# A change to a kernel

A Trainium2 kernel in Tile. Each change is traced through the code before it is run; then its result is given, and at the end why.

## The inputs

From the reference program:

~~~python
D_MODEL = 1024
BATCH = 1
SEQ = 256
DEPTH = 2
CTX_LEN = 256
GRID_W = 64
DA_HEADS = 6
DA_DIM = 32
DA_VDIM = 2 * DA_DIM
MLA_HEADS = 6
MLA_NOPE = 64
MLA_ROPE = 32
MLA_VDIM = 64
MLA_Q_RANK = 256
MLA_KV_RANK = 128
RET_HEADS = 4
RET_DIM = 64
RET_CHUNK = 128
DA_WIDTH = DA_HEADS * DA_VDIM
MLA_WIDTH = MLA_HEADS * MLA_VDIM
RET_WIDTH = RET_HEADS * RET_DIM
MIX_WIDTH = DA_WIDTH + MLA_WIDTH + RET_WIDTH
IN_SPLIT_SIZES = (DA_HEADS * 2 * DA_DIM, DA_HEADS * 2 * DA_DIM, DA_HEADS * DA_VDIM,
                  MLA_Q_RANK, MLA_KV_RANK, MLA_ROPE,
                  RET_WIDTH, RET_WIDTH, RET_WIDTH, RET_WIDTH)
IN_COLS = sum(IN_SPLIT_SIZES)
ATTN_ROT_DIM = 32
ROPE_BASE = 10000.0
Q_BLOCK = 128
N_EXPERTS = 16
N_GROUPS = 4
EXPERTS_PER_GROUP = N_EXPERTS // N_GROUPS
TOPK_GROUP = 1
TOP_K = 2
D_EXPERT = 512
ROUTED_SCALE = 1.0
N_MOD = 6
ALPHA = (2 * DEPTH) ** 0.25
BETA = (8 * DEPTH) ** -0.25
LN_EPS = 1e-5
RMS_EPS = 1e-6
~~~

The reference program's inputs, by name, type and shape:

~~~text
x: float32 [1, 256, 1024]
c: float32 [1, 1024]
ctx: float32 [1, 256, 1024]
c_ctx: float32 [1024]
w_ada: float32 [2, 1024, 6144]
b_ada: float32 [2, 6144]
w_in: float32 [2, 1024, 2592]
da_lambda: float32 [2, 4, 32]
da_subln: float32 [2, 64]
mla_q_norm: float32 [2, 256]
mla_w_uq: float32 [2, 256, 576]
mla_kv_norm: float32 [2, 128]
mla_w_ukv: float32 [2, 128, 768]
ret_decay_f: float32 [2, 4]
ret_decay_b: float32 [2, 4]
w_out: float32 [2, 1024, 1024]
ln1_g: float32 [2, 1024]
ln1_b: float32 [2, 1024]
router_w: float32 [1024, 16]
router_b: float32 [16]
exp_w1: float32 [2, 16, 1024, 512]
exp_w3: float32 [2, 16, 1024, 512]
exp_w2: float32 [2, 16, 512, 1024]
ln2_g: float32 [2, 1024]
ln2_b: float32 [2, 1024]
~~~

## The kernel

This version passes the check below. Parts that the changes do not touch are left out, as marked.

~~~python
import math
from contextlib import ExitStack
import numpy as np
import concourse.bass as bass
import concourse.tile as tile
from concourse import mybir
F32 = mybir.dt.float32
F32R = mybir.dt.float32r
BF = mybir.dt.bfloat16
I32 = mybir.dt.int32
AF = mybir.ActivationFunctionType
ALU = mybir.AluOpType
AX = mybir.AxisListType
PS = bass.MemoryType.PSUM
DRAM = bass.MemoryType.DRAM
DEPTH = 2
ALPHA = float((2 * DEPTH) ** 0.25)
# ... lines 18 to 21 left out
BIG = 8192.0
# ... lines 23 to 36 left out
PLANS = ([_one(14), _one(15), _two(6, 13, 96), _one(0), _one(1), _two(7, 12, 96), _one(2), _two(8, 11, 64), _one(3),
          _two(9, 10, 64), _one(4), _one(5)],
         [_two(15, 14, 64), _two(0, 13, 96), _two(1, 12, 96)] + [_two(j - 1, 14 - j, 64) for j in range(3, 8)])
CST = {}
PRM = {}
BRO = {}
def _columns(table, parts):
    off = 0
    for name, n in parts:
        table[name] = (off, n)
        off += n
    return off
# ... lines 49 to 55 stand in the diff
NBRO = _columns(BRO, [("dec", 16), ("lam", 256), ("rb", 16)])
def _constants():
    f = np.float32
    t = np.zeros((128, NCST), f)
    def put(name, a):
        o, n = CST[name]
        t[:, o:o + n] = np.asarray(a, f).reshape(-1, n) if np.ndim(a) > 1 else a
    i = np.arange(128)
    put("ident", np.eye(128))
    put("dpos", np.maximum(i[None, :] - i[:, None], 0))
    put("dneg", np.maximum(i[:, None] - i[None, :], 0))
    put("cp1", np.tile(i + 1, (128, 1)))
    put("cm", np.tile(128 - i, (128, 1)))
    put("iota", np.tile(i, (128, 1)))
    put("blk", (i[:, None] // 64 == i[None, :] // 64) / 64.0)
    tok = np.arange(256)
    r, c = (tok // 64).astype(f), (tok % 64).astype(f)
    for rot, cn, sn in ((32, "C2d", "S2d"), (64, "C2r", "S2r")):
        n = rot // 4
        fr = (f(10000.0) ** (-np.arange(n, dtype=f) / f(n))).astype(f)
        ang = np.concatenate([r[:, None] * fr, c[:, None] * fr], -1).astype(f)
        cos = np.repeat(np.cos(ang), 2, axis=1)
        sin = np.stack([-np.sin(ang), np.sin(ang)], -1).reshape(256, rot)
        put(cn, cos.reshape(2, 128, rot).transpose(1, 0, 2).reshape(128, 2 * rot))
        put(sn, sin.reshape(2, 128, rot).transpose(1, 0, 2).reshape(128, 2 * rot))
    put("p", i[:, None])
    put("rp", 127 - i[:, None])
    put("eidx", np.tile(np.arange(16), (128, 1)))
    put("xdesc", np.tile(48 - np.arange(48), (128, 1)))
    put("half", np.repeat(np.eye(2), 64, axis=0) / 64.0)
    key = np.tile(15 - np.arange(16), (128, 1))
    key[:, 0], key[:, 1] = -16384, -32768
    put("keya", key)
    slots = np.array([s for plan in PLANS for s in sum(plan, [])])
    ranks, lows, caps = slots.T
# ... lines 91 to 96 stand in the diff
        self.nc, self.aps, self.widths = nc, aps, widths
        self.next = 0
        self.used = 0
        self.tiles = {}
        self.ring_of = {}
        self.rings = []
        self.known = len(aps)
        self.load_of = {}
        self.rooms = []
    def add_ring(self, pool, bufs, tag, limit, halves=False, most=None):
        self.rings.append({"pool": pool, "free": bufs, "bufs": bufs, "tag": tag, "limit": limit, "halves": halves})
        self.pump(most)
# ... lines 109 to 111 left out
    def drop_ring(self):
        r = self.rings.pop()
        assert r["free"] == r["bufs"], (r["free"], r["bufs"])
    def pump(self, most=None, after=None):
        end = min(len(self.aps), self.known) if most is None else min(len(self.aps), self.known, self.next + most)
        while self.next < end:
# ... lines 118 to 126 left out
            if r is None:
                t = self.rooms.pop(0)
                parts = [t[:, 0:1024], t[:, 1024:2048]]
            elif r["halves"]:
# ... lines 131 to 134 left out
            if after is not None:
                self.nc.scalar.copy(parts[0][:, 0:1], after)
            src = self.aps[n]
            if isinstance(src, tuple):
# ... lines 139 to 143 left out
                self.tiles[n] = parts
            else:
                self.tiles[n] = t[:, :self.widths[n]]
                load = self.nc.sync.dma_start(self.tiles[n], src() if callable(src) else src)
# ... lines 148 to 150 left out
    def take(self):
        n = self.used
        self.used += 1
        return self.tiles[n]
    def done(self, n=None):
        n = self.used - 1 if n is None else n
        self.tiles.pop(n)
        r = self.ring_of.pop(n)
# ... lines 159 to 161 left out
class Engine:
    def __init__(self, eng, total, key):
        self._eng, self._total, self._key = eng, total, key
    def __getattr__(self, name):
        f = getattr(self._eng, name)
        def call(*args, **kw):
            n = 0
            for a in list(args) + list(kw.values()):
                if isinstance(a, bass.AP) or hasattr(a, "shape"):
                    n = max(n, int(np.prod(a.shape[1:])))
# ... lines 172 to 174 left out
def build(tc, x_in, ctx_in, wada, win, wout, wexp, wqkv, rw, prm_in, bro_in, lnr, cst_in, out, dbg=None):
# ... lines 176 to 178 left out
    V, A = Engine(nc.vector, load, "V"), Engine(nc.scalar, load, "A")
    G, T, S = nc.gpsimd, nc.tensor, nc.sync
# ... lines 181 to 194 left out
        for n, (_, w) in enumerate(CHUNKS):
# ... lines 196 to 216 left out
    def want_exp(l):
        def by_columns(s, c, n):
            w = weights(l, s, c)
            def half():
# ... lines 221 to 269 left out
    ring = es.enter_context(tc.tile_pool(name="ring", bufs=1))
    hlp = es.enter_context(tc.tile_pool(name="hlp", bufs=4))
    ps = es.enter_context(tc.tile_pool(name="ps", bufs=2, space=PS))
    dr = es.enter_context(tc.tile_pool(name="dr", bufs=1, space=DRAM))
    RA, RB = 3, ((4, 3), (3, 6))
# ... lines 275 to 284 left out
    nc.scalar.dma_start(bro, bass.AP(tensor=bro_in.tensor, offset=bro_in.offset, ap=[[0, 128], [1, NBRO]]))
    def C(name):
        o, n = CST[name]
        return cst[:, o:o + n]
# ... lines 289 to 294 left out
    ident = C("ident")
# ... lines 296 to 305 left out
    def copy(out, in_, eng=None):
        if eng is None:
            n = int(np.prod(out.shape[1:]))
            eng = "A" if load["A"] + n / 1.2 + 170 < load["V"] + n / 0.96 + 70 else "V"
        if eng == "A":
            A.copy(out, in_)
        else:
            V.tensor_copy(out, in_)
# ... lines 314 to 321 left out
    def split(raw, n, pool=None, tags=("wh", "wl"), sub=None, high=None, into=None):
        h, lo = into() if into else ((pool or hlp).tile([128, 1024], F32R, tag=t, name=t) for t in tags)
        if high is None:
            A.copy(h[:, :n], raw)
# ... lines 326 to 329 left out
    def split_win(w, sub=(None, None), into=None, parts=((0, 1), (2, 3))):
        pieces = {}
        for half, qs in enumerate(parts):
            raw = ws.take()
            for n, q in enumerate(qs):
                pieces[q] = split(raw[:, 2 * n * w:2 * n * w + 2 * w], 2 * w, sub=sub[half], into=(into or {}).get(q))
            ws.done()
        return pieces
    def mm3(o, lh, ll, rh, rl, start, stop):
        T.matmul(o, lhsT=lh, rhs=rh, start=start, stop=False, skip_group_check=True)
        T.matmul(o, lhsT=lh, rhs=rl, start=False, stop=False, skip_group_check=True)
        T.matmul(o, lhsT=ll, rhs=rh, start=False, stop=stop, skip_group_check=True)
# ... lines 342 to 351 left out
    def scalars(pool):
# ... lines 353 to 357 left out
        V.tensor_scalar(tri_b, C("dpos"), 0.0, None, op0=ALU.is_gt)
# ... lines 359 to 365 left out
        V.tensor_scalar(ueq, t2, 1.0, None, op0=ALU.is_equal)
        V.scalar_tensor_tensor(t2, t2, -1.0, ueq, op0=ALU.add, op1=ALU.add)
# ... lines 368 to 372 left out
        V.tensor_scalar_min(tm, tm, 0.0)
        V.tensor_sub(lg, tm, t3)
        bl = B("lam").rearrange("p (l a b d) -> p l a b d", l=2, a=2, b=2)
        V.tensor_mul(lamv, bl[:, :, :, 0], bl[:, :, :, 1])
        V.reduce_sum(lams.rearrange("p (l a) -> p l a", l=2), lamv, axis=AX.X)
        A.activation(lams, lams, AF.Exp)
        for l in range(2):
            V.tensor_sub(nlam[:, l:l + 1], lams[:, 2 * l + 1:2 * l + 2], lams[:, 2 * l:2 * l + 1])
            V.tensor_scalar_add(nlam[:, l:l + 1], nlam[:, l:l + 1], -LAM_INIT[l])
            V.tensor_scalar_mul(gsub[:, l:l + 1], R("subln")[:, l:l + 1], 1.0 - LAM_INIT[l])
    modT = [cp.tile([128, 6, 8, 2], F32, name=f"modT{l}") for l in range(2)]
    hsc = cp.tile([128, 2, 8, 2], F32, name="hsc")
# ... lines 385 to 390 stand in the diff
            def run():
                if k == 0:
                    box["o"] = acc()
                w = ws.take()
                for c in range(4):
                    T.matmul(box["o"][32 * c:32 * c + 32, :], lhsT=sc32[:, k, :], rhs=w[:, 512 * c:512 * c + 512],
                             start=(k == 0), stop=(k == 7), skip_group_check=True)
                ws.done()
            return run
        def fin():
            rows = pool.tile([128, 512], F32, tag=tag, name="modrows", bufs=bufs)
            copy(rows, box["o"])
            tp = tpb()
            for q in range(4):
                T.transpose(tp[:, 128 * q:128 * q + 128], rows[:, 128 * q:128 * q + 128], ident)
            v = tp.rearrange("p (q c r) -> p q c r", q=4, c=4)
            for c2 in range(2):
                for c1 in range(2):
                    m = 2 * g + c2
                    b = R("bada")[:, 48 * l + 8 * m + 4 * c1:48 * l + 8 * m + 4 * c1 + 4]
                    V.tensor_tensor(modT[l][:, m, 4 * c1:4 * c1 + 4, :], v[:, :, 2 * c2 + c1, 0:2],
                                    b.unsqueeze(2).to_broadcast([128, 4, 2]), op=ALU.add)
# ... lines 413 to 416 left out
    def first_ada(g, pool):
        o = acc()
        for c in range(2):
            w = ws.take()
            for k in range(4):
                T.matmul(o[32 * k:32 * k + 32, :], lhsT=sc32[:, 4 * c + k, :], rhs=w[:, 512 * k:512 * k + 512],
                         start=(c == 0), stop=(c == 1), skip_group_check=True)
            ws.done()
        rows = pool.tile([128, 512], F32, tag="w5", name="modrows", bufs=3)
        copy(rows, o)
        tp = tpb()
        for q in range(4):
            T.transpose(tp[:, 128 * q:128 * q + 128], rows[:, 128 * q:128 * q + 128], ident)
        m = pool.tile([128, 4, 2], F32, tag="m4", name="m4", bufs=2)
        V.reduce_sum(m, tp.rearrange("p (q c r) -> p q r c", q=4, c=4)[:, :, 0:2, :], axis=AX.X)
        for n in range(2):
            V.tensor_tensor(hsc[:, 1 - n, 2 * g:2 * g + 2, :], m[:, 2 * n:2 * n + 2, :],
                            bias0[:, n, 2 * g:2 * g + 2].unsqueeze(2).to_broadcast([128, 2, 2]), op=ALU.add)
    def gains(name, l):
        return R(name).rearrange("p (l k) -> p l k", l=2)[:, l]
    def post_mods(l):
        m = modT[l]
        rt = cp.tile([128, 4, 2, 8], F32, tag="rt", name="rt")
        for s in range(2):
            V.tensor_copy(rt[:, 0, s, :], m[:, 2, :, s])
            V.tensor_copy(rt[:, 3, s, :], m[:, 5, :, s])
            V.scalar_tensor_tensor(rt[:, 1, s, :], m[:, 4, :, s], 1.0, gains("ln1g", l), op0=ALU.add, op1=ALU.mult)
            V.scalar_tensor_tensor(rt[:, 2, s, :], m[:, 4, :, s], 1.0, gains("ln1b", l), op0=ALU.add, op1=ALU.mult)
            V.tensor_add(rt[:, 2, s, :], rt[:, 2, s, :], m[:, 3, :, s])
        tp = tpb()
        T.transpose(tp[0:64, 0:128], rt.rearrange("p a s k -> p (a s k)"), ident)
        rr = cp.tile([64, 128], F32, tag="rr", name="rr")
        copy(rr, tp[0:64, 0:128])
        nc.scalar.dma_start(rowd[l], rr)
        rows_of[l], rt_of[l] = rr, rt
    def h_scales(l):
        m = modT[l]
        for s in range(2):
            V.scalar_tensor_tensor(hsc[:, 0, :, s], m[:, 1, :, s], 1.0, gains("ln2g", l - 1), op0=ALU.add, op1=ALU.mult)
            V.scalar_tensor_tensor(hsc[:, 1, :, s], m[:, 1, :, s], 1.0, gains("ln2b", l - 1), op0=ALU.add, op1=ALU.mult)
            V.tensor_add(hsc[:, 1, :, s], hsc[:, 1, :, s], m[:, 0, :, s])
    def row(dst, l, a, s):
        src = rowd[l][(a * 2 + s) * 8:(a * 2 + s) * 8 + 8, :]
        nc.scalar.dma_start(dst, bass.AP(tensor=src.tensor, offset=src.offset, ap=[[0, 128], [1, 1024]]))
    def spread(dst, src, q0, scale=1.0):
        K = src.shape[0]
        for n in range(2):
            tp = tpb()
            for k in range(4):
                q = q0 + 4 * n + k
                T.matmul(tp[:, 128 * k:128 * k + 128], lhsT=ident[0:K, q:q + 1].to_broadcast([K, 128]), rhs=src,
                         start=True, stop=True, skip_group_check=True)
            d = dst[:, 512 * n:512 * n + 512]
            if scale == 1.0:
                copy(d, tp)
            else:
                A.activation(d, tp, AF.Copy, scale=scale)
    def lnrow(dst, which, l, queue=None):
        src = lnr[which, l]
        (queue or nc.scalar).dma_start(dst, bass.AP(tensor=src.tensor, offset=src.offset, ap=[[0, 128], [1, 1024]]))
    class Norm:
        def __init__(self, pool, n, bufs=2):
# ... lines 479 to 482 left out
        def half(self, t, j, r):
# ... lines 484 to 541 left out
    def attention(l, mx, at, hH, hL, ready=(), head=None):
        last = l == DEPTH - 1
        NT = 2 if last else 4
        W = NT * 128
        tiles = range(NT)
# ... lines 547 to 586 left out
                KK = [hlp.tile([128, 2, 512], F32R, tag="wh", name="KK") for _ in range(2)]
# ... lines 588 to 668 left out
        def first_stacks():
            prepare, turn = stack_steps(0)
            n0 = len(turn)
            more = stack_steps(1)
# ... lines 673 to 870 left out
        dx = hlp.tile([128, 2, 512], F32, tag="wh", name="dx")
# ... lines 872 to 889 left out
        for dst, src, c0 in ((rkT, zkv, 0), (rqT, zqg, 0), (gT, zqg, 256)):
# ... lines 891 to 940 left out
        for p_ in range(2):
            o = acc()
            for i in tiles:
                oc = o[:, 128 * i:128 * i + 128]
# ... lines 945 to 1005 left out
    def second_norm(l, pool):
        xT, x2 = x1t["T"][:, 0], x1t["t"]
        g = pool.tile([128, 512], F32, tag="w5", name="g2", bufs=3)
        for n, name in enumerate(("ln2g", "ln2b")):
            V.tensor_copy(g[:, 8 * n:8 * n + 8], gains(name, l))
        for k in range(8):
            V.tensor_scalar(xT[:, k], xT[:, k], g[:, k:k + 1], g[:, 8 + k:9 + k], op0=ALU.mult, op1=ALU.add)
        for i in range(2):
            for n in range(2):
                tp = tpb()
                for k in range(4):
                    T.transpose(tp[:, 128 * k:128 * k + 128], xT[:, 4 * n + k, 128 * i:128 * i + 128], ident)
                copy(x2[:, i, 512 * n:512 * n + 512], tp)
    mixer = Mix(0)
    at_stack = ExitStack()
    at = at_stack.enter_context(tc.tile_pool(name="at0", bufs=1, side="right"))
# ... lines 1022 to 1041 left out
    for l in range(DEPTH):
        last = l == DEPTH - 1
        NT = 2 if last else 4
        W = NT * 128
        tiles = range(NT)
        ns = 1 if last else 2
# ... lines 1048 to 1052 left out
        mH, mL = mixer.pair("m", W)
        pieces = []
        def wout_half(pool, tags):
            for half in range(2):
                raw = ws.take()
                for q in range(2):
                    pieces.append(split(raw[:, 1024 * q:1024 * q + 1024], 1024, pool, tags, V if pool else G, high=None if pool else G))
                ws.done()
        wout_half(None, ("wh", "wl"))
        by_time = (0, 1, 2, 6, 7, 3, 4, 5)
        for b in by_time:
            copy(mH[:, b, :], mix[:, b, :])
            V.tensor_sub(low(mL, b)[:, 0], mix[:, b, :], mH[:, b, :].bitcast(F32))
        at_stack.close()
        hps = ExitStack()
# ... lines 1068 to 1074 stand in the diff
            A.copy(h, raw)
            c = 1024 - PF
            V.tensor_tensor(lo[:, :c], raw[:, :c], h[:, :c].bitcast(F32), op=ALU.subtract)
            G.tensor_tensor(lo[:, c:], raw[:, c:], h[:, c:].bitcast(F32), op=ALU.subtract)
            return h, lo
        def wsplits():
            raw = ws.take()
            r = [wsplit(raw[:, 1024 * q:1024 * q + 1024]) for q in range(2)]
            ws.done()
            return r
        first_splits = []
        lns = ExitStack()
        lnp = lns.enter_context(tc.tile_pool(name=f"lnp{l}", bufs=1))
        if last:
# ... lines 1089 to 1105 left out
        for s in range(ns):
            for a in range(2):
                G.tensor_tensor(rws[:, s, :, 16 * a:16 * a + 16], rwt, rt_of[l][:, 1 + a, s].unsqueeze(2).to_broadcast([128, 8, 16]),
                                op=ALU.mult)
            for k in range(8):
                T.matmul(tp[:, 32 * s:32 * s + 32], lhsT=one.to_broadcast([128, 128]), rhs=rws[:, s, k],
                         start=(k == 0), stop=(k == 7), skip_group_check=True)
# ... lines 1113 to 1117 left out
        for i in tiles:
# ... lines 1119 to 1122 left out
            h2 = h2a[:, i, :] if last else lnp.tile([128, 1024], F32, tag="h2", name="h2", bufs=2)
            xT = lnp.tile([128, 8, 128], F32, tag="xT", name="xT", bufs=2)
            halves = [slice(512 * n, 512 * n + 512) for n in range(2)]
# ... lines 1126 to 1134 left out
            if i == NT - 1:
                wos.close()
                if not last:
                    for _ in range(2):
                        first_splits += wsplits()
                mixer.stack.close()
                if not last:
# ... lines 1142 to 1148 left out
                ws.add_ring(ringb, RB[l][0], "w", marks[l], most=None if last else 3)
                if last:
                    ws.add_ring(hlp, 4, ("wh", "wl"), marks[l], True)
            for n, c in enumerate(halves):
                tn = lnp.tile([128, 512], F32, tag="tn", name="tn", bufs=3)
                V.tensor_mul(tn, os_[n], m2r[:, c])
                V.scalar_tensor_tensor(xn[:, c], xn[:, c], ALPHA, tn, op0=ALU.mult, op1=ALU.add)
                tp = tpb()
                for k in range(4):
                    T.transpose(tp[:, 128 * k:128 * k + 128], xn[:, 512 * n + 128 * k:512 * n + 128 * k + 128], ident)
                A.copy(xT[:, 4 * n:4 * n + 4, :], tp.rearrange("p (k t) -> p k t", t=128))
                for k in range(4 * n, 4 * n + 4):
                    T.matmul(lgt[:, 16 * i:16 * i + 16], lhsT=xT[:, k, :], rhs=rws[:, st, k, 0:16], start=(k == 0),
                             stop=(k == 7), skip_group_check=True)
                nrm.half(0, n, xn[:, c])
            _, rs, shift = nrm.finish(True)[0]
            off = lnp.tile([128, 16], F32, tag="off", name="off", bufs=2)
            V.scalar_tensor_tensor(off, csum[:, st, 0:16], shift, csum[:, st, 16:32], op0=ALU.mult, op1=ALU.add)
            V.scalar_tensor_tensor(lgs[:, i], lgt[:, 16 * i:16 * i + 16], rs, off, op0=ALU.mult, op1=ALU.add)
            if i == NT - 1:
                A.activation(tab, rs, AF.Sigmoid)
            def normalised(i=i, xn=xn, h2=h2, rs=rs, shift=shift, gpr=gpr, bpr=bpr):
                A.activation(xn, xn, AF.Identity, bias=shift, scale=rs)
                for c, eng in zip(halves, (V, G)):
# ... lines 1173 to 1180 left out
        rp_ = rbs.enter_context(tc.tile_pool(name=f"rt{l}", bufs=1, side="right"))
        def small(name, shape, dt=F32):
            return rp_.tile([128] + shape, dt, name=name)
# ... lines 1184 to 1205 left out
        V.tensor_tensor(hi, first, second, op=ALU.max)
        V.tensor_tensor(lo_, first, second, op=ALU.min)
# ... lines 1208 to 1214 left out
        V.tensor_tensor(g2, g2, g3, op=ALU.max)
# ... lines 1216 to 1235 left out
        V.tensor_tensor(gm, gm, gwin.unsqueeze(3).to_broadcast([128, NT, 2, 2]), op=ALU.mult)
# ... lines 1237 to 1247 left out
        ring2 = hps.enter_context(tc.tile_pool(name=f"ringc{l}", bufs=1))
        ws.add_ring(ring2, RB[l][1], "w", marks[l], most=None if last else 0)
        pp = acc()
        for i in tiles:
            T.matmul(pp[:, 16 * i:16 * i + 16], lhsT=tri_b, rhs=seb[:, i, :], start=True, stop=(i == 0),
                     skip_group_check=True)
            for j in range(i):
                T.matmul(pp[:, 16 * i:16 * i + 16], lhsT=ones_b, rhs=seb[:, j, :], start=False, stop=(j == i - 1),
                         skip_group_check=True)
# ... lines 1257 to 1268 left out
            V.tensor_tensor(t, p, bc("thr"), op=ALU.is_gt)
            V.tensor_tensor(t, t, bc("beyond"), op=ALU.mult)
# ... lines 1271 to 1274 left out
        V.scalar_tensor_tensor(key, pp[:, 16 * NT:16 * NT + 16], 16.0, C("keya"), op0=ALU.mult, op1=ALU.add)
# ... lines 1276 to 1279 left out
        V.tensor_tensor(s256, key.unsqueeze(1).to_broadcast(bc3), key.unsqueeze(2).to_broadcast(bc3), op=ALU.is_gt)
        V.reduce_sum(rank, s256, axis=AX.X)
        V.tensor_tensor(slot_of, rank.unsqueeze(1).to_broadcast(bc3), CL("srank").unsqueeze(2).to_broadcast(bc3),
                        op=ALU.is_equal)
# ... lines 1284 to 1290 left out
        _, regs = nc.values_load_multi_w_load_instructions(
# ... lines 1292 to 1298 left out
        posm = small("posm", [NT, 16])
# ... lines 1300 to 1303 left out
        ex = exs.enter_context(tc.tile_pool(name=f"ex{l}", bufs=1))
# ... lines 1305 to 1320 left out
        def next_beyond():
# ... lines 1322 to 1331 left out
            xb = small("xb", [1])
# ... lines 1333 to 1355 left out
        def beyond_products(xo, ei, yy, halves_of_tile):
# ... lines 1357 to 1360 left out
            for c in range(6):
# ... lines 1362 to 1377 left out
                if c >= 4:
                    for k in range(2):
                        kk = 2 * (c - 4) + k
                        for n in range(2):
                            T.matmul(yy[:, 512 * n:512 * n + 512], lhsT=xo[0][:, kk, :],
                                     rhs=wt[k][:, 512 * n:512 * n + 512], start=(kk == 0),
                                     stop=(kk == 3), skip_group_check=True)
        halves = [slice(512 * n, 512 * n + 512) for n in range(2)]
        plan = PLANS[l]
        NX = len(plan)
        Os, OTs, gms, xs_of, us, ys_of = {}, {}, {}, {}, {}, {}
# ... lines 1389 to 1393 left out
        def ones_at(t):
            Os[t] = []
            for i in tiles:
                O = rp_.tile([128, 128], F32, tag="O", name="O", bufs=2 * NT)
                for n, s in enumerate(slots_of(l, t)):
                    pos = (pos0 if s < 2 else posm)[:, i, s:s + 1]
                    if n == 0:
                        V.tensor_scalar(O, C("iota"), pos, None, op0=ALU.is_equal)
                    else:
                        V.scalar_tensor_tensor(O, C("iota"), pos, O, op0=ALU.is_equal, op1=ALU.add)
                Os[t].append(O)
        def sums_at(o, O, of):
            for i in tiles:
                T.matmul(o, lhsT=O[i], rhs=of(i), start=(i == 0), stop=(i == NT - 1), skip_group_check=True)
        def gates_at(t, O, o):
            ss = slots_of(l, t)
            w = len(ss)
            sums_at(o[:, 0:2 * w], O, lambda i: (first_two if ss[0] < 2 else gts)[:, i, ss[0]:ss[0] + w])
            def take(dst):
                for n, (_, p0, np_) in enumerate(plan[t]):
                    V.tensor_copy(dst[p0:p0 + np_], o[p0:p0 + np_, 2 * n:2 * n + 1])
            return take
        def transposed_ones(dst, O):
            tp = tpb()
            for i in tiles:
                T.transpose(tp[:, 128 * i:128 * i + 128], O[i], ident)
            copy(dst, tp[:, 0:W])
        def mm6(ops, start, stop, order):
            same = ops[0][0] is ops[1][0]
            for j, ps_ in enumerate(order):
                for n, (o, lh, ll, rh, rl) in enumerate(ops):
                    T.matmul(o, lhsT=ll if ps_ == 2 else lh, rhs=rl if ps_ == 1 else rh,
                             start=start and j == 0 and not (same and n), stop=stop and j == 2 and not (same and not n),
                             skip_group_check=True)
        def up(t, between):
            o = sbig()
            x = xs_of.pop(t)
            for c in range(4):
                if len(plan[t]) == 1:
# ... lines 1433 to 1435 left out
                    ob = o[:, halves[c // 2]]
                    early = len(first_splits) > 0
                    for q in range(2):
                        h, lo = first_splits.pop(0) if early else wsplit(raw[:, 1024 * q:1024 * q + 1024])
                        kk = 4 * (c % 2) + 2 * q
                        mm6([(ob, xH[:, kk + k, :], xL[:, kk + k, :], h[:, halves[k]], lo[:, halves[k]]) for k in range(2)],
# ... lines 1442 to 1444 left out
                else:
                    for c2 in range(2):
                        raw = ws.take()
                        for q in range(2):
                            kk = 4 * (c % 2) + 2 * c2 + q
                            for r0, r1, e in groups(t):
                                T.matmul(o[r0:r1, halves[c // 2]], lhsT=x[:, kk, r0:r1], rhs=raw[e][:, halves[q]],
                                         start=(kk == 0), stop=(kk == 7), skip_group_check=True)
# ... lines 1453 to 1455 left out
            u = ex.tile([128, 512], F32, tag="u", name="u", bufs=2)
            A.activation(u, o[:, 0:512], AF.Sigmoid)
            V.scalar_tensor_tensor(u, u, gms.pop(t), o[:, 0:512], op0=ALU.mult, op1=ALU.mult)
            V.tensor_mul(u, u, o[:, 512:1024])
            us[t] = u
        def hidden(t):
            u = us[t]
            tp = tpb()
            for k in range(4):
                T.transpose(tp[:, 128 * k:128 * k + 128], u[:, 128 * k:128 * k + 128], ident)
            uH = ex.tile([128, 4, 128], F32R, tag="uH", name="uH", bufs=2)
            d = uH.rearrange("p k t -> p (k t)")
            if len(plan[t]) == 1:
                uL = ex.tile([128, 4, 128], F32R, tag="uL", name="uL", bufs=2)
                A.copy(d, tp)
                V.tensor_sub(uL.rearrange("p k t -> p (k t)"), tp, d.bitcast(F32))
                us[t] = uH, uL
            else:
                copy(d.bitcast(F32), tp)
                us[t] = uH[:].bitcast(F32)
        def down(t, between=((),) * 4, final=None, pieces=None):
# ... lines 1477 to 1482 stand in the diff
                    ym = ex.tile([128, 512], F32, tag="u", name="ym", bufs=2)
                    V.tensor_mul(ym, src, final[:, halves[n]])
                    src = ym
                A.copy(yH, src)
                V.tensor_sub(yL, src, yH.bitcast(F32))
                ys_of[t].append((yH, yL))
            if pieces is not None:
                uH, uL = u
                for n in range(2):
                    o = sbig()[:, 0:512]
                    for kk in range(4):
                        h, lo = pieces[kk]
                        for j, (lh, r) in enumerate(((uH, h), (uH, lo), (uL, h))):
                            T.matmul(o, lhsT=lh[:, kk, :], rhs=r[:, halves[n]], start=(kk == 0 and j == 0),
                                     stop=(kk == 3 and j == 2), skip_group_check=True)
# ... lines 1498 to 1502 left out
            if len(plan[t]) == 1:
                o = sbig()
                uH, uL = u
                for kk in range(4):
# ... lines 1507 to 1509 left out
                    mm6([(o[:, halves[n]], uH[:, kk, :], uL[:, kk, :], h[:, halves[n]], lo[:, halves[n]])
# ... lines 1511 to 1515 left out
            elif final is not None:
                o = sbig()
                for n in range(2):
                    for c in range(2):
                        raw = ws.take()
                        for k in range(2):
                            kk = 2 * c + k
                            for r0, r1, e in groups(t):
                                T.matmul(o[r0:r1, halves[n]], lhsT=u[:, kk, r0:r1], rhs=raw[e][:, halves[k]],
                                         start=(kk == 0), stop=(kk == 3), skip_group_check=True)
# ... lines 1526 to 1528 left out
                    parts_of(o[:, halves[n]], n)
                return
            else:
                o = sbig()
                for kk in range(4):
                    raw = ws.take()
                    for n in range(2):
                        for r0, r1, e in groups(t):
                            T.matmul(o[r0:r1, halves[n]], lhsT=u[:, kk, r0:r1], rhs=raw[e][:, halves[n]],
                                     start=(kk == 0), stop=(kk == 3), skip_group_check=True)
# ... lines 1539 to 1541 left out
            for n in range(2):
                parts_of(o[:, halves[n]], n)
        def from_ring():
            t = ringb.tile([128, 2048], F32, tag="w", name="wo", bufs=RB[l][0])
# ... lines 1546 to 1550 left out
        for i in tiles:
            for x in (first_two, gts):
                G.tensor_scalar(x[:, i, :, 1], C("p").to_broadcast([128, x.shape[2]]), 1.0, 128.0 * i + 1.0, op0=ALU.mult,
                                op1=ALU.add)
        V.tensor_copy(first_two[:, :, :, 0], gt[:, :, 0:2])
        def at_slots():
            by_slot(cnt, pp[:, 16 * NT:16 * NT + 16])
            for i in tiles:
                by_slot(gts[:, i, :, 0], gt[:, i])
            end = small("end", [16])
            V.tensor_tensor(end, cnt, CL("thr"), op=ALU.is_gt)
            V.tensor_tensor(end, end, CL("beyond"), op=ALU.mult)
            V.tensor_tensor(end, end, cnt, op=ALU.add)
            for m in range(NM):
                V.tensor_scalar(VX[:, m, :], end, 128.0 * (m + 1), None, op0=ALU.is_gt)
        if last:
            at_slots()
            f = x1t["f"]
            G.memset(f, 0.0)
            gains1 = ex.tile([16, 128], F32, name="gains1")
            for n in range(2):
                nc.scalar.dma_start(gains1[8 * n:8 * n + 8], lnr[n, l].rearrange("(k c) -> k c", c=128))
            def first_gain(which, op):
                lr = ex.tile([128, 1024], F32, name="lr")
                spread(lr, gains1, 8 * which, ALPHA)
                for i in tiles:
                    G.tensor_tensor(x1[:, i, :], x1[:, i, :], lr, op=op)
            def pick(dst, O):
# ... lines 1579 to 1589 left out
            def to_tokens(j):
                O = Os.pop(j)
                OTs[j] = rp_.tile([128, W], F32R, tag="OT", name="OT", bufs=3)
# ... lines 1593 to 1595 left out
            def combine(j, n, dst):
                yH, yL = ys_of[j][n]
                for i in tiles:
                    oc = acc()
                    OT = OTs[j][:, 128 * i:128 * i + 128]
                    T.matmul(oc, lhsT=OT, rhs=yH, start=True, stop=False, skip_group_check=True)
                    T.matmul(oc, lhsT=OT, rhs=yL, start=False, stop=True, skip_group_check=True)
                    d = dst(i)[:, halves[n]]
                    V.tensor_add(d, d, oc)
            def combines(j):
                return [lambda n=n: combine(j, n, lambda i: f[:, i]) for n in range(2)]
# ... lines 1607 to 1615 left out
            beyond = tiles_beyond()
            m5r = ex.tile([128, 1024], F32, name="m5r")
            spread(m5r, rows_of[l], 48)
            with tc.manual_schedule(engines=only_pe):
                for j in range(1, NX):
                    steps = [[], [lambda j=j: to_tokens(j)], [], []]
                    if j > 1:
                        steps[0] = [lambda j=j: hidden(j - 1)]
                    if j != 2:
                        steps[2] = combines(0 if j == 1 else j - 2)
                    if j + 1 < NX:
                        ones_at(j + 1)
                    up(j, steps)
                    if j in (2, 4):
                        first_gain(j // 2 - 1, (ALU.mult, ALU.add)[j // 2 - 1])
                    if j + 1 < NX:
# ... lines 1632 to 1634 left out
                hidden(NX - 1)
                first, second = combines(NX - 2)
                def so_far(c, eng):
                    for i in tiles:
                        eng.tensor_tensor(f[:, i, c], f[:, i, c], m5r[:, c], op=ALU.mult)
                        eng.tensor_tensor(x1[:, i, c], x1[:, i, c], f[:, i, c], op=ALU.add)
                down(NX - 1, [[first, lambda: so_far(halves[0], V)], [second, lambda: so_far(halves[1], G)],
                              [lambda: combine(NX - 1, 0, lambda i: x1[:, i])], []], m5r)
                combine(NX - 1, 1, lambda i: x1[:, i])
            rows2 = ring2.tile([128, 2048], F32, tag="w", name="rows2", bufs=RB[l][1])
# ... lines 1645 to 1647 left out
            for _ in range(3):
                ws.drop_ring()
            with tc.For_i(0, beyond, 1):
                ei, pj, gj = next_beyond()
                gp = acc()
                O = [ones_beyond(i, pj) for i in tiles]
                for i in tiles:
                    T.transpose(gp[:, 128 * i:128 * i + 128], O[i], ident)
                sums_at(gp[:, 256:258], O, lambda i: gj[:, i])
                gpl = small("gpl", [1])
                V.tensor_copy(gpl, gp[:, 256:257])
                ot = ex.tile([128, 512], F32, tag="u", name="ot", bufs=2)[:, 0:W]
                V.tensor_copy(ot, gp[:, 0:W])
                xo = ex.tile([128, 8, 128], F32, name="xo", tag="x", bufs=2)
                pick(xo, O)
                yy = sbig()
                beyond_products((xo[:, 0:4], xo[:, 4:8]), ei, yy, from_ring)
                for n in range(2):
                    yo = ex.tile([128, 512], F32, tag="yH", name="yo", bufs=2)
                    V.scalar_tensor_tensor(yo, yy[:, halves[n]], gpl, m5r[:, halves[n]], op0=ALU.mult, op1=ALU.mult)
                    for i in tiles:
                        oc = acc()
                        T.matmul(oc, lhsT=ot[:, 128 * i:128 * i + 128], rhs=yo, start=True, stop=True)
                        V.tensor_add(x1[:, i, halves[n]], x1[:, i, halves[n]], oc)
            a, b = x1[:, 0], x1[:, 1]
            junk = ex.tile([128, 1024], F32, name="lr")
            ab = ex.tile([128, 4], F32, name="ab")
            A.activation(junk, b, AF.Copy, scale=1.0 / 1024, accum_out=ab[:, 0:1])
            A.activation(junk, b, AF.Square, scale=1.0 / 32, accum_out=ab[:, 1:2])
            nrm = Norm(ex, 1)
            for n in range(2):
                nrm.half(0, n, a[:, halves[n]])
            mean, rs, _ = nrm.finish(False)[0]
# ... lines 1681 to 1685 left out
            for c in halves:
                V.scalar_tensor_tensor(a[:, c], a[:, c], mean, g2r[:, c], op0=ALU.subtract, op1=ALU.mult)
            for c in halves:
                V.scalar_tensor_tensor(a[:, c], a[:, c], rs, b2r[:, c], op0=ALU.mult, op1=ALU.add)
                S.dma_start(out[0:128, c], a[:, c])
            for c in halves[::-1]:
                A.activation(b[:, c], b[:, c], AF.Identity, bias=ab[:, 2:3], scale=ab[:, 1:2])
                (V if c.start == 0 else G).tensor_tensor(b[:, c], b[:, c], g2r[:, c], op=ALU.mult)
            for c in halves:
                V.tensor_tensor(b[:, c], b[:, c], b2r[:, c], op=ALU.add)
                nc.scalar.dma_start(out[128:256, c], b[:, c])
            rbs.close()
        else:
            tmpi = small("tmpi", [1])
            NXG = 3
            xg = [ex.tile([128, 1024], F32, name=f"xg{n}", tag=f"xg{n}") for n in range(NXG)]
# ... lines 1702 to 1707 stand in the diff
                V.scalar_tensor_tensor(gi, ll[:, 1:2], -1.0, tmpi, op0=ALU.add, op1=ALU.add)
                G.indirect_dma_start(out=x, out_offset=None, in_=h2d[:, :],
                                     in_offset=bass.IndirectOffsetOnAxis(ap=gi, axis=0),
                                     bounds_check=W - 1, oob_is_err=False)
            def lists(t):
                ll = acc()
                take = gates_at(t, Os[t], ll)
                gather(xg[t % NXG], ll)
# ... lines 1716 to 1723 stand in the diff
                    for k in range(4):
                        T.transpose(tp[:, 128 * k:128 * k + 128], x[:, 512 * g + 128 * k:512 * g + 128 * k + 128], ident)
                    d = dst[:, 4 * g:4 * g + 4, :].rearrange("p k t -> p (k t)")
                    A.copy(d, tp)
                    if ll is not None:
                        V.tensor_sub(ll[:, 4 * g:4 * g + 4, :].rearrange("p k t -> p (k t)"), tp, d.bitcast(F32))
            def tokens(t):
                xH = ex.tile([128, 8, 128], F32R, tag="xH", name="xH")
                if len(plan[t]) == 1:
                    xL = ex.tile([128, 8, 128], F32R, tag="xL", name="xL")
                    place(xH, xg[t % NXG], xL)
                    xs_of[t] = xH, xL
                else:
                    xs_of[t] = xH[:].bitcast(F32)
                    place(xs_of[t], xg[t % NXG])
            def add_to_stream(k, oc, share=False):
                for s in range(2):
                    if share and s:
                        t = tile2("uL", "t")[:, 0]
                        A.activation(t, oc[:, 256:512], AF.Copy, scale=modT[l][:, 5, k, 1:2])
                        G.tensor_tensor(xT[:, 1, k], xT[:, 1, k], t, op=ALU.add)
# ... lines 1745 to 1760 stand in the diff
                    ones_at(t)
                    lists(t)
                ws.pump(after=gms[1])
                for t in range(2):
                    to_tokens(t)
# ... lines 1766 to 1773 stand in the diff
                        steps[0].insert(0, lambda t=t: hidden(t - 1))
                    if t + NXG < NX:
                        ones_at(t + NXG)
                    up(t, steps)
                    if t + 1 < NX:
                        tokens(t + 1)
                    if t == 1:
                        beyond = tiles_beyond()
                    more = [[], [lambda t=t: lists(t + NXG)], [], [lambda t=t: to_tokens(t + NXG)]]
                    if t + NXG >= NX:
                        more = [[]] * 4
                    if t:
                        down(t - 1, more)
# ... lines 1787 to 1795 stand in the diff
                    pieces += wsplits()
            for _ in range(2):
                ws.drop_ring()
            with tc.For_i(0, beyond, 1):
                ei, pj, gj = next_beyond()
                O = [rp_.tile([128, 128], F32, tag="O", name="O", bufs=2 * NT) for _ in tiles]
                for i in tiles:
# ... lines 1803 to 1815 stand in the diff
                V.tensor_scalar_mul(yo, yy.rearrange("p (k c) -> p k c", c=128), gpl)
                for k in range(8):
                    oc = acc()
                    T.matmul(oc, lhsT=yo[:, k], rhs=ot, start=True, stop=True)
                    add_to_stream(k, oc)
            ws.rings[0]["limit"] = 10 ** 9
            ws.known = marks["known", 1]
            ws.pump()
            means = [tpb()[:, 0:256] for _ in range(2)]
            sums = {}
            def stats_of(s, k):
                x = xT[:, s, k]
                T.matmul(means[s], lhsT=mean_of.to_broadcast([128, 128]), rhs=x, start=(k == 0), stop=(k == 7),
                         skip_group_check=True)
                if k == 0:
                    sums[s] = ex.tile([128, 256], F32, name=f"sums{s}")
                sq = tile2("uH", "sq")[:, 0] if k else sums[s]
                A.activation(sq, x, AF.Square)
                if k:
                    (G if s else V).tensor_tensor(sums[s], sums[s], sq, op=ALU.add)
            abs_, stats, norm = {}, {}, {}
            def by_token(s):
                row_ = ex.tile([128, 256], F32, name=f"mean{s}")
                A.copy(row_[0:1], means[s][0:1])
                norm[s] = sbig()
                o = norm[s][:, 0:4]
                for i in range(2):
                    c = slice(128 * i, 128 * i + 128)
                    T.matmul(o[:, i:i + 1], lhsT=row_[0:1, c], rhs=one[0:1], start=True, stop=True, skip_group_check=True)
                    T.matmul(o[:, 2 + i:3 + i], lhsT=sums[s][:, c], rhs=mean_of, start=True, stop=True, skip_group_check=True)
                mv = ex.tile([128, 4], F32, name=f"mv{s}")
                ab_ = abs_[s] = ex.tile([128, 2, 2], F32, name=f"ab{s}")
                V.tensor_copy(mv, o)
                V.tensor_tensor(ab_[:, 0], mv[:, 0:2], mv[:, 0:2], op=ALU.mult)
                V.scalar_tensor_tensor(ab_[:, 0], mv[:, 2:4], LN_EPS, ab_[:, 0], op0=ALU.add, op1=ALU.subtract)
# ... lines 1851 to 1853 left out
            def on_partitions(s):
                tp = norm[s] = norm[s][:, 512:1024]
                for a in range(2):
                    for i in range(2):
                        c = 256 * a + 128 * i
                        T.matmul(tp[:, c:c + 128], lhsT=abs_[s][:, a, i:i + 1].to_broadcast([128, 128]), rhs=ident,
                                 start=True, stop=True, skip_group_check=True)
                stats[s] = tile2("yH", "r")
                A.copy(stats[s].rearrange("p a t -> p (a t)"), tp)
            with tc.manual_schedule(engines={mybir.EngineType.DVE, mybir.EngineType.PE}):
                down(NX - 1, more + [[]], pieces=pieces)
                for k in range(8):
                    combine(NX - 1, k, True)
# ... lines 1867 to 1872 left out
            ready = split_win(CHUNKS[0][1], (G, None))
# ... lines 1874 to 1880 left out
            with tc.manual_schedule(engines={mybir.EngineType.DVE, mybir.EngineType.Activation}):
# ... lines 1882 to 1885 left out
                def normalise(n, s, k0, k1):
# ... lines 1887 to 1889 left out
                    for a, op in ((0, ALU.mult), (1, ALU.add)):
                        (G if n > 1 and n % 2 and a else V).tensor_tensor(x, x, src[:, a:a + 1].to_broadcast(sh), op=op)
                def modulate(n, s, k0, k1):
# ... lines 1893 to 1896 left out
                    A.copy(hH[:, k0:k1, 256 * s:256 * s + 256], hf[:, 0:k1 - k0])
                def lower(n, s, k0, k1):
                    for k in range(k0, k1):
                        (G if k % 2 else V).tensor_tensor(low(hL, k)[:, 0, 256 * s:256 * s + 256], hfs[n][:, k - k0],
# ... lines 1901 to 1903 left out
                for n, j in enumerate(jobs):
# ... lines 1905 to 1966 left out
~~~

## The check

Each version is built for the chip and then run in the instruction-level simulator with its race detector on. The run must end, and the outputs must be finite and agree with the reference within bounds. A version can fail by a data race, a semaphore race, a deadlock, NaN or inf, wrong values, a read of memory that it has not written, or a refusal by the build. The simulator fills memory that was never written with NaN and refuses most reads of bytes that still belong to an earlier tile. Tile gives a tile its slot at its first write; tiles of one tag take their slots in the order in which the code first writes them, while other ready work may be reordered; a deadlock over slots is found when the kernel is built. The race detector takes semaphore waits and drains, with what follows from them, as order. Queue order serves between TensorE's matmuls and transposes, except in the row-tile case below; on another engine it does not order a compute instruction's write after an earlier compute instruction's read, whatever the distance. It also counts as data races, when nothing orders them, two engines on one PSUM bank and 32-partition quadrant, reads included; two matmuls from different row tiles of one tiling mode into one bank and quadrant; and two Pool instructions in which different Q7 cores both read or both write the same 16 partitions, the cores being counted from each operand's start partition. A wait on an engine's compute instruction covers its earlier compute instructions. Most reads of SBUF or PSUM bytes last written under another tensor's name are refused, padding included.

## Change 1, to the kernel above

~~~diff
--- before.py
+++ after.py
@@ -49,7 +49,7 @@
 NCST = _columns(CST, [("ident", 128), ("dpos", 128), ("dneg", 128), ("cm", 128),
                       ("iota", 128), ("last", 1), ("blk", 128), ("C2d", 64), ("S2d", 64), ("C2r", 128), ("S2r", 128),
                       ("p", 1), ("rp", 1), ("eidx", 16), ("xdesc", 48),
-                      ("half", 2), ("keya", 16), ("srank", 32), ("thr", 32), ("beyond", 32)])
+                      ("half", 2), ("keya", 16), ("srank", 32), ("thr", 32), ("beyond", 32), ("row0", 16)])
 CST["cp1"] = (CST["iota"][0] + 1, 128)
 NPRM = _columns(PRM, [("c", 8), ("cc", 8), ("subln", 2), ("qn", 4), ("kvn", 2), ("lgp", 8),
                       ("ln1g", 16), ("ln1b", 16), ("ln2g", 16), ("ln2b", 16), ("bada", 96)])
@@ -91,6 +91,7 @@
     put("srank", np.tile(ranks, (128, 1)))
     put("thr", np.tile(np.where(lows == 0, caps, 0) + 0.5, (128, 1)))
     put("beyond", np.tile(128 - caps, (128, 1)))
+    put("row0", np.tile([128 * t for t, x in enumerate(PLANS[0]) for _ in x], (128, 1)))
     return t
 class Stream:
     def __init__(self, nc, aps, widths):
@@ -385,6 +386,9 @@
     rowd = [dr.tile([64, 128], F32, name=f"rowd{l}") for l in range(2)]
     rows_of, rt_of = {}, {}
     h2d = dr.tile([512, 1024], F32, name="h2d")
+    BY_ROWS = len(PLANS[0]) - 2
+    ZROW = 128 * BY_ROWS
+    yd = dr.tile([ZROW + 1, 1024], F32, name="yd")
     def ada(l, g, pool, tag, bufs):
         box = {}
         def step(k):
@@ -1068,7 +1072,7 @@
         if last:
             hp2 = hps.enter_context(tc.tile_pool(name=f"hp2{l}", bufs=1))
             h2a = hp2.tile([128, NT, 1024], F32, name="h2a")
-        PF = 512
+        PF = 384
         def wsplit(raw):
             h = hlp.tile([128, 1024], F32R, tag="wh", name="wh")
             lo = hlp.tile([128, 1024], F32R, tag="wl", name="wl")
@@ -1477,6 +1481,11 @@
             u = us.pop(t)
             ys_of[t] = []
             def parts_of(src, n):
+                if not last and t < BY_ROWS:
+                    rows = ex.tile([128, 512], F32, tag=("yH", "yL")[n], name="rows", bufs=2)
+                    copy(rows, src)
+                    nc.scalar.dma_start(yd[128 * t:128 * t + 128, halves[n]], rows)
+                    return
                 yH = ex.tile([128, 512], F32R, tag="yH", name="yH", bufs=2)
                 yL = ex.tile([128, 512], F32R, tag="yL", name="yL", bufs=2)
                 if final is not None:
@@ -1702,6 +1711,33 @@
             for t in xg:
                 A.activation(t.rearrange("p (a b) -> p a b", b=128), ident.unsqueeze(1).to_broadcast([128, 8, 128]),
                              AF.Copy, scale=0.0)
+            zeros = small("zeros", [8])
+            V.memset(zeros, 0.0)
+            nc.scalar.dma_start(yd[ZROW:ZROW + 1].rearrange("a (p c) -> (a p) c", p=128), zeros)
+            place_ = small("place_", [NT, 16])
+            off_ = small("off_", [NT, 16])
+            two = small("two", [NT, 2])
+            twoi = small("twoi", [NT, 2], I32)
+            def rows_of_tokens():
+                V.tensor_scalar(off_, posm, 127.5, BIG, op0=ALU.is_gt, op1=ALU.mult)
+                V.tensor_scalar(place_, posm, 0.0, BIG, op0=ALU.is_lt, op1=ALU.mult)
+                V.tensor_tensor(off_, off_, place_, op=ALU.add)
+                V.tensor_tensor(place_, posm, C("row0")[:, None, :].to_broadcast([128, NT, 16]), op=ALU.add)
+                V.tensor_tensor(place_, place_, off_, op=ALU.add)
+                V.tensor_reduce(two[:, :, 0], place_, axis=AX.X, op=ALU.min)
+                V.tensor_tensor(off_, place_, two[:, :, 0:1].to_broadcast([128, NT, 16]), op=ALU.is_equal)
+                V.scalar_tensor_tensor(place_, off_, BIG, place_, op0=ALU.mult, op1=ALU.add)
+                V.tensor_reduce(two[:, :, 1], place_, axis=AX.X, op=ALU.min)
+                V.tensor_scalar_min(two, two, float(ZROW))
+                V.tensor_copy(twoi, two)
+            def token_rows():
+                r = [ex.tile([128, 1024], F32, name=f"fr{i}", tag=f"xg{i}") for i in tiles]
+                for n, op in enumerate((ALU.bypass, ALU.add)):
+                    for i in tiles:
+                        G.indirect_dma_start(out=r[i], out_offset=None, in_=yd[:, :],
+                                             in_offset=bass.IndirectOffsetOnAxis(ap=twoi[:, i, n:n + 1], axis=0),
+                                             bounds_check=ZROW, oob_is_err=False, compute_op=op)
+                return r
             def gather(x, ll):
                 gi = rp_.tile([128, 1], I32, tag="gi", name="gi", bufs=4)
                 V.tensor_scalar(tmpi, ll[:, 1:2], 0.0, BIG, op0=ALU.is_equal, op1=ALU.mult)
@@ -1716,8 +1752,10 @@
                 gms[t] = rp_.tile([128, 1], F32, tag="gp", name="gp", bufs=NXG + 2)
                 take(gms[t])
             def to_tokens(t):
-                OTs[t] = rp_.tile([128, W], F32R, tag="OT", name="OT", bufs=NXG + 3)
-                transposed_ones(OTs[t], Os.pop(t))
+                O = Os.pop(t)
+                if t >= BY_ROWS:
+                    OTs[t] = rp_.tile([128, W], F32R, tag="OT", name="OT", bufs=2)
+                    transposed_ones(OTs[t], O)
             def place(dst, x, ll=None):
                 for g in range(2):
                     tp = tpb()
@@ -1745,16 +1783,19 @@
                         continue
                     V.scalar_tensor_tensor(xT[:, s, k], oc[:, 256 * s:256 * s + 256], modT[l][:, 5, k, s:s + 1],
                                            xT[:, s, k], op0=ALU.mult, op1=ALU.add)
-            def combine(t, k, share=False):
+            def combine(t, k, share=False, rows=None):
                 c = slice(128 * (k % 4), 128 * (k % 4) + 128)
                 oc = acc()
+                for i, r in enumerate(rows or ()):
+                    T.matmul(oc[:, 128 * i:128 * i + 128], lhsT=r[:, 128 * k:128 * k + 128], rhs=ident, start=(i == 0),
+                             stop=False, is_transpose=True, skip_group_check=True)
                 for n, y in enumerate(ys_of[t][k // 4]):
-                    T.matmul(oc, lhsT=y[:, c], rhs=OTs[t], start=(n == 0), stop=(n == 1), skip_group_check=True)
+                    T.matmul(oc, lhsT=y[:, c], rhs=OTs[t], start=(n == 0 and not rows), stop=(n == 1), skip_group_check=True)
                 add_to_stream(k, oc, share)
             def tile2(tag, name):
                 return ex.tile([128, 2, 256], F32, tag=tag, name=name, bufs=2)
-            def combines(t):
-                return [[lambda k=k: combine(t, k) for k in (2 * q, 2 * q + 1)] for q in range(4)]
+            def combines(t, rows=None):
+                return [[lambda k=k: combine(t, k, rows=rows) for k in (2 * q, 2 * q + 1)] for q in range(4)]
             level()
             with tc.manual_schedule(engines=only_pe):
                 for t in range(2):
@@ -1766,8 +1807,9 @@
                 tokens(0)
                 at_slots()
                 ones_at(2)
+                rows_of_tokens()
                 for t in range(NX):
-                    steps = combines(t - 2) if t > 1 else [[] for _ in range(4)]
+                    steps = [[] for _ in range(4)]
                     if t == 0:
                         steps[1], steps[3] = [lambda: lists(2)], [lambda: to_tokens(2)]
                     if t:
@@ -1787,9 +1829,11 @@
                     else:
                         for x in sum(more, []):
                             x()
+                    if t == BY_ROWS:
+                        by_token_ = token_rows()
                 hidden(NX - 1)
                 pieces = []
-                more = combines(NX - 2)
+                more = combines(NX - 2, by_token_)
                 for x in more.pop(0):
                     x()
                 for c in range(2):
@@ -1803,13 +1847,15 @@
                     V.tensor_scalar(O[i], C("iota"), pj[:, i:i + 1], None, op0=ALU.is_equal)
                 ll = acc()
                 sums_at(ll[:, 0:2], O, lambda i: gj[:, i])
-                gather(xg[0], ll)
+                xb = ex.tile([128, 1024], F32, tag="xg0", name="xb")
+                G.memset(xb, 0.0)
+                gather(xb, ll)
                 gpl = small("gpl", [1])
                 V.tensor_copy(gpl, ll[:, 0:1])
-                ot = rp_.tile([128, W], F32R, tag="OT", name="ot", bufs=NXG + 3)[:].bitcast(F32)
+                ot = rp_.tile([128, W], F32R, tag="OT", name="ot", bufs=2)[:].bitcast(F32)
                 transposed_ones(ot, O)
                 xo = ex.tile([128, 8, 128], F32R, tag="xH", name="xo")[:].bitcast(F32)
-                place(xo, xg[0])
+                place(xo, xb)
                 yy = sbig()
                 beyond_products((xo[:, 0:4], xo[:, 4:8]), ei, yy, from_ring)
                 yo = ex.tile([128, 8, 128], F32R, tag="xL", name="yo")[:].bitcast(F32)
~~~

### Trace

**Step 1. The diff, hunk by hunk.**
- Constants: `row0` adds 16 columns to `cst`, filled by `put("row0", ...)` from the slots of `PLANS[0]`.
- `BY_ROWS = len(PLANS[0]) - 2`, `ZROW`, and DRAM tile `yd` of `[ZROW + 1, 1024]`.
- `PF` goes from 512 to 384, which moves columns of `lo` between V and G.
- `parts_of`: for `not last and t < BY_ROWS`, a `rows` tile (tag `yH` or `yL`) is copied and sent to `yd`.
- New `zeros`, `place_`, `off_`, `two`, `twoi`; new `rows_of_tokens` and `token_rows`, the latter with tiles of tags `xg0` to `xg3` and indirect DMAs.
- `to_tokens`: `OT` tiles only for `t >= BY_ROWS`; `bufs` goes from `NXG + 3` = 6 to 2.
- `combine` and `combines` take `rows` and put transposes into the accumulator bank first.
- Main loop: the per-tile combines go, `rows_of_tokens()` is called, and `token_rows()` runs at `t == BY_ROWS`.
- After it, `more = combines(NX - 2, by_token_)`.
- Beyond loop: `xb` (tag `xg0`) with a memset replaces `xg[0]`; `ot` has `bufs=2`.

**Step 2. Constants and row numbers.** `PLANS[0]` has 12 entries: `_one(14)`, `_one(15)`, `_two(6, 13, 96)`, `_one(0)`, `_one(1)`, `_two(7, 12, 96)`, `_one(2)`, `_two(8, 11, 64)`, `_one(3)`, `_two(9, 10, 64)`, `_one(4)`, `_one(5)`. That is 8 singles and 4 pairs, so 16 slots, matching the width of `row0`. `BY_ROWS` = 10, `ZROW` = 1280, and `yd` has 1281 rows. For t = 10 or 11, `row0` is 1280 or more, and `V.tensor_scalar_min(two, two, float(ZROW))` clamps such places to the zero row. Tiles 10 and 11 therefore stay out of the gather, as `combine` needs.

**Step 3. Are all rows of `yd` written before the gather?** Tile t writes rows 128t to 128t+127, both halves, through `nc.scalar.dma_start(yd[128 * t:128 * t + 128, halves[n]], rows)`. At trip t = 10, `down(t - 1, more)` is `down(9)`, and only then does `by_token_ = token_rows()` run. Row 1280 comes from `zeros`, 128 × 8 = 1024 values. Everything indexed has a writer, and Tile tracks the DRAM tile's dependency.

**Step 4. The accumulating gather.** The first pass uses `ALU.bypass`, the second `ALU.add`, both from G. The Trainium skill's DMA page puts accumulation on the software path only and asks that the earlier DMA's semaphore be waited for. Both name the tile `r[i]`, so Tile records a write after write and supplies that wait. The indices repeat only on the source side. No fault is found here.

**Step 5. The transposes in `combine`.** `oc` is one bank, 512 fp32. At i = 0, `start=(i == 0)` clears the bank's bits and columns 0 to 127 are set. For i = 1 to 3 the columns 128 to 511 have clear bits, so they are overwritten and set. The first matmul has `start=(n == 0 and not rows)`, which is False, and adds. The PSUM page measures that an fp32 transpose sets its bits, unlike narrower ones. Source `r`, `ident` and `oc` are all fp32. The sum is sound.

**Step 6. Slots of tag `xg0` before the beyond loop.** `ex` is opened with `bufs=1`, and the `xg` tiles set no `bufs`, so `xg0` has one slot. `fr0` takes it after the last use of `xg[0]`: `tokens(9)` reads index 9 % 3 = 0 at trip t = 8. `tokens(11)`, at trip 10, uses index 2 and also precedes `token_rows()`. That handover closes.

**Step 7. When does `fr0` die?** `more = combines(NX - 2, by_token_)` holds four entries, for k = (0,1), (2,3), (4,5), (6,7). `for x in more.pop(0): x()` runs k = 0 and 1. The next loop is `for c in range(2):` with body `pieces += wsplits()`, which pops nothing. Three entries remain. They are passed on in `down(NX - 1, more + [[]], pieces=pieces)`, which stands after `with tc.For_i(0, beyond, 1):`. The place inside `down` that calls its `between` entries is left out; yet the combines for k = 2 to 7 of tile 10 have no other caller, and six of the eight blocks of the stream need them. So `T.matmul(..., lhsT=r[:, 128 * k:128 * k + 128], rhs=ident, ...)` reads `fr0` after the beyond loop.

**Step 8. Is the slot asked for in between?** Inside the loop stands `xb = ex.tile([128, 1024], F32, tag="xg0", name="xb")`, then `G.memset(xb, 0.0)`, its first write. It needs the only `xg0` slot. That slot is released after the last reader of `fr0`, which lies after the loop in code order. The readers cannot move ahead of the loop: each of these combines writes a new tile from `acc()`, the loop first writes tiles from `acc()` earlier in code order, and the loop is a unit. The memset waits for later matmuls, and they wait for the loop. The old code wrote the existing tile `xg[0]`, so it asked for no slot.

**Step 9. Tag `OT`, checked separately.** With `bufs=2`, `to_tokens(10)` and `to_tokens(11)` fill both slots. `OTs[11]` is read by `combine(NX - 1, k, True)`, printed after the loop; `OTs[10]` is read by the remaining combines of step 7. In the loop, `ot = rp_.tile([128, W], F32R, tag="OT", name="ot", bufs=2)` is a third tile, first written by `transposed_ones(ot, O)`. No slot is free. Before the change there were six slots, so two live tiles and `ot` fitted. This is the same circular wait, independent of `xg0`.

**Step 10. Remaining places.**
- Space: `OT` loses 4 × 2 KiB, `xg3` adds 4 KiB, and the small tiles add well under 1 KiB. The pools differ and the full total cannot be formed.
- `rows` in tags `yH` and `yL`: [128, 512] fp32 is the tiles' size, and each is released by its DMA.
- `PF = 384`: `c` = 640, and V and G still cover all 1024 columns of `lo`.
- `yo` and `xo` keep their tags and are not newly held across the loop.

**Step 11. Weighing.** The arithmetic, the gather and the PSUM accumulation hold up. Two slot requests in the beyond loop, `xb` on `xg0` and `ot` on `OT`, each wait on tiles whose last readers are coded after the loop. `xb` is met first. The cycle does not depend on the runtime value of `beyond`, because slots are assigned at build. The forecast is a deadlock over slots found when the kernel is built.

Verdict before the run: it deadlocks (chance of passing: 4 in 100).

### Result

The version deadlocked.

~~~text
DeadlockException: Deadlock detected!
Tile w152_6482 (needed by I-6483, InstDMACopy from kernel.py::148) is waiting for a slot of tag 'w' of pool 'ring' (bufs=3); all of that tag's slots are held by w149_6280, w150_6282, w151_6284.
Tile wh_6474 (needed by I-6476, InstTensorCopy from kernel.py::174) is waiting for a slot of tag 'wh' (without tag= or offset=, a tile's tag is its name) of pool 'hlp' (bufs=4); all of that tag's slots are held by wh_6085, wh_6090, wh_6095, wh_6100.
Tile xb_6159 (needed by I-6106, BassTileLoopBlock from kernel.py::1843) is waiting for a slot of tag 'xg0' of pool 'ex0' (bufs=1); all of that tag's slots are held by fr0_5875.
If the tiles on a line above must be live at the same time, raise bufs= for their tag or give some of them another tag.
  line 2009, in kernel: with tile.TileContext(nc, schedule_with_timeline_sim=True) as tc:
~~~

## Trying a fix

Steps 7 and 8 found this: xb_6159 waits inside the loop block for `xg0` of `ex0`, held by fr0_5875. Step 9 adds `OT`, unreported here. The w152_6482 and wh_6474 waits likely follow. `xb` can precede `yo` on `xL`; `OT` needs three slots.

~~~diff
--- before.py
+++ after.py
@@ -1755,5 +1755,5 @@
                 O = Os.pop(t)
                 if t >= BY_ROWS:
-                    OTs[t] = rp_.tile([128, W], F32R, tag="OT", name="OT", bufs=2)
+                    OTs[t] = rp_.tile([128, W], F32R, tag="OT", name="OT", bufs=3)
                     transposed_ones(OTs[t], O)
             def place(dst, x, ll=None):
@@ -1848,10 +1848,10 @@
                 ll = acc()
                 sums_at(ll[:, 0:2], O, lambda i: gj[:, i])
-                xb = ex.tile([128, 1024], F32, tag="xg0", name="xb")
+                xb = ex.tile([128, 1024], F32, tag="xL", name="xb")
                 G.memset(xb, 0.0)
                 gather(xb, ll)
                 gpl = small("gpl", [1])
                 V.tensor_copy(gpl, ll[:, 0:1])
-                ot = rp_.tile([128, W], F32R, tag="OT", name="ot", bufs=2)[:].bitcast(F32)
+                ot = rp_.tile([128, W], F32R, tag="OT", name="ot", bufs=3)[:].bitcast(F32)
                 transposed_ones(ot, O)
                 xo = ex.tile([128, 8, 128], F32R, tag="xH", name="xo")[:].bitcast(F32)
~~~

`up(11)` frees `xL` before the loop; `place` ends `xb` before `yo` asks for that slot, and both tiles are 4 KiB. The third `OT` slot serves `ot` beside tiles 10 and 11. `OT` takes 6 KiB instead of the original 12, which outweighs `xg3` at 4 KiB plus under 1 KiB of small tiles. The left-out body of `beyond_products`, and a race or wrong values not reached before, remain risks. Chance of passing: 77 in 100.

The patched version passed the check.

The run confirms that both slot requests of the loop now close and that the outputs agree; it was not run on a chip. The patch cures the fault and keeps the row gather. It gives up one `OT` slot of the saving, three instead of two, and `xb` now shares the slot of `yo`. That `beyond_products` leaves `xL` alone was a guess at left-out lines. Neither retagging `xb` nor the third `OT` slot was tested alone.

## Why change 1 failed

The deciding rule is in the stated check: a tile takes its slot at its first write, so a tile first written inside the loop block needs a slot that is free, or whose last reader can be scheduled before the block, or whose holder is used only inside the block and earlier in it. The old kernel was protected by gathering into the existing `xg[0]`, with no `fr0`, and by six `OT` slots.

On a chip. The build stops while the instructions are being ordered, so no program exists and nothing reaches a chip.

The trace in hindsight. The forecast was right. Steps 7 and 8 decided it, and the third `Tile` line of the message names exactly the pair of tiles that they name. Step 7 rested on a left-out line, the place where `down` calls its `between` entries; the held `fr0` fits its inference.

The second fault, `ot` on `OT` in step 9, is not named by the message, and no run shows it by itself: two slots, with `OTs[10]` and `OTs[11]` both still to be read. The patched version gives the tag a third slot.

To carry over. When a change keeps tiles alive across a loop block, list each tile first written inside the loop, and check that its tag has at least one slot beyond those whose last readers are coded after the loop; include tags whose `bufs` the change lowers.
